# A change to a kernel

A Trainium2 kernel in raw Bass. Each change is traced through the code before it is run; then its result is given, and at the end why.

## The inputs

From the reference program:

~~~python
D_MODEL = 1024
BATCH = 1
SEQ = 256
DEPTH = 2
MIX_WIDTH = D_MODEL
HEAD_DIM = 64
DA_WIDTH = MIX_WIDTH // 2
DA_HEADS = DA_WIDTH // (2 * HEAD_DIM)
SB_WIDTH = MIX_WIDTH - DA_WIDTH
SB_HEADS = SB_WIDTH // HEAD_DIM
ROPE_DIM = HEAD_DIM // 4
ROPE_THETA = 500000.0
Q_BLOCK = 128
N_GROUPS = 4
EXPERTS_PER_GROUP = 8
N_EXPERTS = N_GROUPS * EXPERTS_PER_GROUP
TOP_K_IN_GROUP = 2
EXPERT_FF = D_MODEL // 4
RMS_EPS = 1e-6
PROJ_WIDTH = 3 * DA_WIDTH + 3 * SB_WIDTH
SPLITS = [DA_WIDTH, 2 * DA_WIDTH, 3 * DA_WIDTH, 3 * DA_WIDTH + SB_WIDTH, 3 * DA_WIDTH + 2 * SB_WIDTH]
kernel_name = 'hybrid_diffattn_stickbreak_hmoe'
_drawn_inputs = setup_inputs
def setup_inputs(seed: int = 0) -> dict:
    key = jax.random.key(seed)
    ks = jax.random.split(key, 20)
    L, D = DEPTH, D_MODEL
    f32 = jnp.float32
    def normal(k, shape, scale):
        return jax.random.normal(k, shape, f32) * scale
    def gain(k, shape):
        return 1.0 + 0.02 * jax.random.normal(k, shape, f32)
    return {
        'x': normal(ks[0], (BATCH, SEQ, D), 1.0),
        'norm1_g': gain(ks[1], (L, D)),
        'w_in': normal(ks[2], (L, D, PROJ_WIDTH), D ** -0.5),
        'q_norm_g': gain(ks[3], (L, HEAD_DIM)),
        'k_norm_g': gain(ks[4], (L, HEAD_DIM)),
        'lambda_q1': normal(ks[5], (L, HEAD_DIM), 0.1),
        'lambda_k1': normal(ks[6], (L, HEAD_DIM), 0.1),
        'lambda_q2': normal(ks[7], (L, HEAD_DIM), 0.1),
        'lambda_k2': normal(ks[8], (L, HEAD_DIM), 0.1),
        'da_out_g': gain(ks[9], (L, 2 * HEAD_DIM)),
        'sb_out_g': gain(ks[10], (L, HEAD_DIM)),
        'w_out': normal(ks[11], (L, MIX_WIDTH, D), MIX_WIDTH ** -0.5),
        'norm2_g': gain(ks[12], (L, D)),
        'w_router_group': normal(ks[13], (L, D, N_GROUPS), D ** -0.5),
        'b_router_group': normal(ks[14], (L, N_GROUPS), 0.01),
        'w_router_expert': normal(ks[15], (L, D, N_EXPERTS), D ** -0.5),
        'b_router_expert': normal(ks[16], (L, N_EXPERTS), 0.01),
        'w_gate': normal(ks[17], (L, N_EXPERTS, D, EXPERT_FF), D ** -0.5),
        'w_up': normal(ks[18], (L, N_EXPERTS, D, EXPERT_FF), D ** -0.5),
        'w_down': normal(ks[19], (L, N_EXPERTS, EXPERT_FF, D), EXPERT_FF ** -0.5),
    }
def setup_inputs(seed=0):
    import zlib
    import numpy as np
    out = dict(_drawn_inputs(seed))
    spreads = {}
    factors = {'da_out_g': 2.68,
     'b_router_group': 7.639,
     'b_router_expert': 9.212,
     'sb_out_g': 3.746,
     'norm2_g': 3.092}
    for name, (base, spread) in spreads.items():
        noise = np.random.default_rng([zlib.crc32(name.encode()), seed]).standard_normal(out[name].shape)
        drawn = base * np.exp(spread * noise) if base else spread * noise
        out[name] = jnp.asarray(drawn.astype(out[name].dtype))
    for name, factor in factors.items():
        out[name] = (out[name] * factor).astype(out[name].dtype)
    return out
~~~

## The kernel

This version passes the check below. Parts that the changes do not touch are left out, as marked.

~~~python
import math
from contextlib import ExitStack
import concourse.bass as bass
import numpy as np
from concourse import mybir
F32 = mybir.dt.float32
I32 = mybir.dt.int32
ALU = mybir.AluOpType
ACT = mybir.ActivationFunctionType
AX = mybir.AxisListType
P = 128
D = 1024
SEQ = 256
DEPTH = 2
TT = SEQ // P
KC = D // P
HD = 64
PAIRS = 4
HALF = D // 2
GROUPS, PER_GROUP, EXPERTS = 4, 8, 32
FF = D // 4
FC = FF // P
LANES = 4
SLOTS = P // LANES
ROUNDS = SEQ // SLOTS
SETS = EXPERTS // LANES
ROPE = HD // 8
ROPE_THETA = 500000.0
EPS = 1e-6
SCALE = HD ** -0.5
NEG = -1e30
BIG = 64.0
DA_Q, DA_K, DA_V, SB_Q, SB_K, SB_V = range(6)
ORDER = [DA_Q, DA_K, SB_Q, SB_K, DA_V, SB_V]
BLOCKS = len(ORDER) + 2
SLOTS_W = 6
SIDE = SLOTS_W
UNITS = BLOCKS + EXPERTS
def block_slot(l, i):
    a, b = ((0, 1), (4, 5)) if l % 2 == 0 else ((4, 5), (0, 1))
    return (a + b + (2, 3) + a)[i]
def lane_slot(l, g, j):
    if j < 2:
        return block_slot(l, 2 + j - 2 * (g % 2))
    return SIDE if j == 2 and g % 2 else j
SB_ORDER = [4, 5, 0, 1, 2, 3]
PROJ_BANK = [(4, 5), (6, 7), (4, 5), (6, 7), (4, 5), (4, 5)]
QKT_BANK = [(0, 1), (2, 3), (2, 3), (0, 1)]
DAS_BANK = [(0, 1), (2, 3), (0, 1)]
DAT_BANK = [6, 7, 6]
SB_BANK = [0, 1, 6, 7, 2, 3]
DAO_BANK = [2, 3]
SBO_BANK = [4, 5]
OT_BANK = [(0, 1), (6, 7)]
OP_BANK = [(2, 4), (3, 5)]
SC_BANK = [(6, 7), (4, 5)]
C_ID, C_GE, C_LT, C_ONE, C_MQ, C_MS, C_IOTA, C_REV, C_OFF, C_COS, C_SIN, C_END = np.cumsum(
# ... lines 58 to 76 left out
def decoder(nc, const, x, norm1_g, w_in, q_norm_g, k_norm_g, lambda_q1, lambda_k1, lambda_q2, lambda_k2,
            da_out_g, sb_out_g, w_out, norm2_g, w_router_group, b_router_group, w_router_expert,
            b_router_expert, w_gate, w_up, w_down, out):
    with ExitStack() as ctx:
        def sb(name, shape, dt=F32):
            return ctx.enter_context(nc.sbuf_tensor(name, shape, dt))
        def sem(name):
            return ctx.enter_context(nc.semaphore(name))
        wbuf = sb("wbuf", [P, SLOTS_W + 1, KC * HALF])
        dnbuf = sb("dnbuf", [P, LANES, FC * D])
        x_sb = sb("x_sb", [P, TT, D])
        xn = sb("xn", [P, TT, D])
        hTbuf = sb("hTbuf", [P, KC * SEQ])
        qkT = sb("qkT", [P, 4 * PAIRS * SEQ])
        cst = sb("cst", [P, C_END])
        g1 = sb("g1", [P, D])
        g2 = sb("g2", [P, D])
        wr = sb("wr", [P, KC, GROUPS + EXPERTS])
        br = sb("br", [P, GROUPS + EXPERTS])
        qkg = sb("qkg", [P, 2, HD])
        dag = sb("dag", [P, 2 * HD])
        sbg = sb("sbg", [P, HD])
        lamv = sb("lamv", [P, 4, HD])
        lams = sb("lams", [P, 4])
        ssq = sb("ssq", [P, TT])
        rstd = sb("rstd", [P, TT])
# ... lines 103 to 122 left out
        ident = cst[:, C_ID:C_GE]
# ... lines 124 to 126 left out
        def over(ap, n):
            return ap.unsqueeze(1).broadcast_to([P, n, ap.shape[1]])
        hT = hTbuf[:, :].rearrange("p (k t) -> p k t", k=KC)
# ... lines 130 to 141 left out
        def take(n):
            at[0] += n
            return qkT[:, at[0] - n:at[0]]
# ... lines 145 to 155 left out
        ps = [ctx.enter_context(nc.psum_tensor(f"bank{i}", [P, HALF], F32)) for i in range(8)]
        ident_in, const_in = sem("ident_in"), sem("const_in")
        x_in = [sem(f"x_in{t}") for t in range(TT)]
        g1_in = [sem(f"g1_in{l}") for l in range(DEPTH)]
        par_in = [sem(f"par_in{l}") for l in range(DEPTH)]
        block_in = [sem(f"block_in{i}") for i in range(BLOCKS)]
        block0_rest_in = sem("block0_rest_in")
        gu_in = [[sem(f"gu_in{p}{j}") for j in range(LANES)] for p in range(2)]
        dn_in = [sem(f"dn_in{j}") for j in range(LANES)]
        out_done = sem("out_done")
        norm_r, h_ready = sem("norm_r"), sem("h_ready")
        hT_ps, hT_d, hT_a = sem("hT_ps"), sem("hT_d"), sem("hT_a")
        proj_ps, proj_out, slot_used = sem("proj_ps"), sem("proj_out"), sem("slot_used")
        qk_ss, qk_r, qk_normed = sem("qk_ss"), sem("qk_r"), sem("qk_normed")
        qkT_ps, qkT_d, qkT_a = sem("qkT_ps"), sem("qkT_d"), sem("qkT_a")
        lam_dot, lam_exp = sem("lam_dot"), sem("lam_exp")
        da_ps, da_max, da_exp, da_mix = sem("da_ps"), sem("da_max"), sem("da_exp"), sem("da_mix")
# ... lines 173 to 177 left out
        oproj_ps, x_attn = sem("oproj_ps"), sem("x_attn")
        lg_ps, rt_diff, rt_exp, rt_asg = sem("lg_ps"), sem("rt_diff"), sem("rt_exp"), sem("rt_asg")
        pos_ps, routed = sem("pos_ps"), sem("routed")
        STEPS = ["sel_ready", "selw_ready", "gathered", "selwT_ps", "hg_d", "hg_a", "selwT_out", "gu_ps", "gate_exp",
# ... lines 182 to 184 left out
        x_moe, x_more, x_done = sem("x_moe"), sem("x_more"), sem("x_done")
        dn_used = sem("dn_used")
        PE_MORE = [more[n] for n in ("gathered", "selwT_ps", "gu_ps", "actT_ps", "dn0_ps", "dn1_ps", "sc0_ps", "sc1_ps")]
        ACT_MORE = [more[n] for n in ("hg_a", "gate_exp", "y_a")]
        DVE_MORE = [more[n] for n in ("sel_ready", "selw_ready", "hg_d", "selwT_out", "act_out", "actT_out", "y_d")] + [x_more]
        def bcast(v, n):
            return v.unsqueeze(0).broadcast_to([P, n])
        def params(l):
            yield qkg[:, 0, :], bcast(q_norm_g[l], HD)
            yield qkg[:, 1, :], bcast(k_norm_g[l], HD)
            for n, v in enumerate((lambda_q1, lambda_k1, lambda_q2, lambda_k2)):
                yield lamv[:, n, :], bcast(v[l], HD)
            yield dag[:, :], bcast(da_out_g[l], 2 * HD)
            yield sbg[:, :], bcast(sb_out_g[l], HD)
            yield g2[:, :], bcast(norm2_g[l], D)
            yield wr[:, :, 0:GROUPS], w_router_group[l].rearrange("(p k) n -> p k n", k=KC)
            yield wr[:, :, GROUPS:], w_router_expert[l].rearrange("(p k) n -> p k n", k=KC)
            yield br[:, 0:GROUPS], bcast(b_router_group[l], GROUPS)
            yield br[:, GROUPS:], bcast(b_router_expert[l], EXPERTS)
        N_PAR = 13 * 16
        w_gate_e = w_gate.rearrange("l e (p k) f -> (l e) p (k f)", k=KC)
        w_up_e = w_up.rearrange("l e (p k) f -> (l e) p (k f)", k=KC)
        w_down_e = w_down.rearrange("l e (p c) d -> (l e) p (c d)", c=FC)
        MORE = ROUNDS - 1
        GATHERS = SETS + 1
        def second_round_early(eng, n_set, most, early):
            with eng.If(most > SLOTS):
                early(eng.snap(n_set * MORE + 1))
# ... lines 213 to 234 left out
        def _(sp_):
            def load_block(l, i):
                free = l * UNITS + (-LANES, -LANES, 0, 0, 0, 0, 1, 2)[i]
                if free > 0:
                    sp_.wait_ge(slot_used, free)
                w, c = (w_in, ORDER[i] * HALF) if i < len(ORDER) else (w_out, (i - len(ORDER)) * HALF)
                dst = wbuf[:, block_slot(l, i), :].rearrange("p (k c) -> p k c", k=KC)
                src = w[l, :, c:c + HALF].rearrange("(k p) c -> p k c", p=P)
                if i == 0:
                    sp_.dma_start(dst[:, 0:KC // 2, :], src[:, 0:KC // 2, :]).then_inc(block_in[0], 16)
                    sp_.dma_start(dst[:, KC // 2:, :], src[:, KC // 2:, :]).then_inc(block0_rest_in, 16)
                else:
                    sp_.dma_start(dst, src).then_inc(block_in[i], 16)
            def load_gu(l, g, parity, j):
                e = g * LANES + (l * EXPERTS + j)
                for h, w in enumerate((w_gate_e, w_up_e)):
                    sp_.dma_start(wbuf[:, lane_slot(l, parity, j), h * KC * FF:(h + 1) * KC * FF], w[e])\
                       .then_inc(gu_in[parity][j], 16)
            def load_set(l, g, parity, lanes=(0, 1, 2)):
                sp_.wait_ge(slot_used, g * LANES + (l * UNITS + BLOCKS - LANES))
                for j in lanes:
                    load_gu(l, g, parity, j)
                sp_.wait_ge(slot_used, g * LANES + (l * UNITS + BLOCKS))
                load_gu(l, g, parity, 3)
                sp_.wait_ge(dn_used, g + l * SETS)
                for j in range(LANES):
                    load_dn(l, g, j)
            def load_dn(l, g, j):
                sp_.dma_start(dnbuf[:, j, :], w_down_e[g * LANES + (l * EXPERTS + j)]).then_inc(dn_in[j], 16)
            sp_.dma_start(x_sb[:, 0, :], x[0, 0:P, :]).then_inc(x_in[0], 16)
            sp_.dma_start(g1[:, :], bcast(norm1_g[0], D)).then_inc(g1_in[0], 16)
            sp_.dma_start(ident, const[:, C_ID:C_GE]).then_inc(ident_in, 16)
            sp_.dma_start(x_sb[:, 1, :], x[0, P:2 * P, :]).then_inc(x_in[1], 16)
            for l in range(DEPTH):
                for i in range(BLOCKS):
                    load_block(l, i)
                    if l == 0 and i == 0:
                        sp_.dma_start(cst[:, C_GE:], const[:, C_GE:]).then_inc(const_in, 16)
                        for dst, src in params(0):
                            sp_.dma_start(dst, src).then_inc(par_in[0], 16)
                for j in range(LANES):
                    sp_.wait_ge(slot_used, l * UNITS + 3 + j)
                    load_gu(l, 0, 0, j)
                sp_.wait_ge(o_ready, (l + 1) * TT)
                for j in range(LANES):
                    load_dn(l, 0, j)
                load_gu(l, 1, 1, 2)
                load_set(l, 1, 1, (0, 1))
                with sp_.Fori(1, SETS // 2) as h:
                    load_set(l, sp_.snap(h * 2), 0)
                    load_set(l, sp_.snap(h * 2 + 1), 1)
            sp_.wait_ge(x_done, DEPTH)
            sp_.dma_start(out[0].rearrange("(t p) d -> p t d", p=P), x_sb[:, :, :]).then_inc(out_done, 16)
            sp_.wait_ge(out_done, 16)
        @block.gpsimd
        def _(pool):
            for l in range(1, DEPTH):
                pool.wait_ge(routed, l)
                nc.gpsimd.dma_start(g1[:, :], bcast(norm1_g[l], D)).then_inc(g1_in[l], 16)
                for dst, src in params(l):
                    nc.gpsimd.dma_start(dst, src).then_inc(par_in[l], 16)
        @block.scalar
        def _(act):
            act.preload_act_table_set("natural_log_exp_and_others")
            def scales(out_ap, in_ap, width):
                nc.scalar.activation(out_ap, in_ap, ACT.Ln, bias=EPS, scale=1.0 / width)
                act.drain()
                return nc.scalar.activation(out_ap, out_ap, ACT.Exp, scale=-0.5)
            def norm(l, t):
                nc.scalar.activation(y, x_sb[:, t, :], ACT.Square, accum_out=ssq[:, t:t + 1])
                act.drain()
                scales(rstd[:, t:t + 1], ssq[:, t:t + 1], D).then_inc(norm_r, 1)
            def hT_half(n, t):
                act.wait_ge(hT_ps, n * 2 * TT + 2 * t + 2)
                nc.scalar.copy(hT[:, 4:8, t * P:(t + 1) * P],
                               ps[2 * t + 1][:, :].rearrange("p (k c) -> p k c", k=4)).then_inc(hT_a, 1)
            def proj_tile(l, i, t):
                act.wait_ge(proj_ps, l * 12 + 2 * i + t + 1)
                if i in (2, 3):
                    act.wait_ge(qkT_ps, l * 8 + 2 * (i - 2) + 2)
                dst = stage[:, i % 2, t, :] if i < 4 else v_sb[:, t, i - 4, :]
                nc.scalar.activation(dst, ps[PROJ_BANK[i][t]][:, :], ACT.Copy, scale=rstd[:, t:t + 1]).then_inc(proj_out, 1)
            def proj(l, i):
                for t in range(TT):
                    proj_tile(l, i, t)
            def qk_scale(l, i):
                act.wait_ge(qk_ss, l * 2 + i + 1)
                scales(hr[:, i * 16:i * 16 + 16], hss[:, i * 16:i * 16 + 16], HD).then_inc(qk_r, 1)
            def qkT_half(l, i):
                act.wait_ge(qkT_ps, l * 8 + 2 * i + 2)
                nc.scalar.copy(qk[:, i, :, P:2 * P], ps[QKT_BANK[i][1]][:, :].rearrange("p (a c) -> p a c", a=PAIRS))\
                  .then_inc(qkT_a, 1)
            def softmax_exp(l, u):
                act.wait_ge(da_max, l * 3 + u + 1)
                keys = P if u == 0 else 2 * P
                heads = HALF // keys
                for e in range(2):
                    for h in range(heads):
                        c = e * heads + h
                        s = s_da[:, u, e, h * keys:(h + 1) * keys]
                        last = nc.scalar.activation(s, s, ACT.Exp, bias=dmax[:, u, c:c + 1],
                                                    accum_out=dsum[:, u, c:c + 1])
                act.drain().then_inc(da_exp, 1)
            def softplus_ln(l, ws):
                for w in ws:
                    n = SB_ORDER.index(w)
                    act.wait_ge(sb_abs, l * 6 + n + 1)
                    nc.scalar.activation(sp[w], sp[w], ACT.Exp)
                act.drain()
                for w in ws:
                    nc.scalar.activation(sp[w], sp[w], ACT.Ln, bias=1.0).then_inc(sb_ln, 1)
            def daT_copy(l, u):
                act.wait_ge(daT_ps, l * 3 + u + 1)
                nc.scalar.copy(aT[u], ps[DAT_BANK[u]][:, :].rearrange("p (b c) -> p b c", b=4)).then_inc(daT_out, 1)
            def break_exp(l, w):
                act.wait_ge(sb_arg, l * 6 + SB_ORDER.index(w) + 1)
                nc.scalar.activation(zm[:, w, :], zm[:, w, :], ACT.Exp).then_inc(sb_a, 1)
            def gather_copy(s, n, dst):
                act.wait_ge(s["gathered"], n)
                nc.scalar.copy(dst[:, 4:8, :], ps[1][:, :].rearrange("p (k s) -> p k s", k=4)).then_inc(s["hg_a"], 1)
            def gate(s, n):
                act.wait_ge(s["gu_ps"], n)
                nc.scalar.activation(eg, ps[2][:, 0:FF], ACT.Exp, scale=-1.0).then_inc(s["gate_exp"], 1)
            def y_copy(s, n):
                act.wait_ge(s["dn1_ps"], n)
                nc.scalar.copy(y[:, HALF:], ps[5][:, :]).then_inc(s["y_a"], 1)
            def early(n):
                gather_copy(more, n, hgT_more)
                gate(more, n)
            def late(n):
                y_copy(more, n)
            def whole(n, r):
                early(n)
                late(n)
            for l in range(DEPTH):
                if l == 0:
                    act.wait_ge(x_in[0], 16)
                else:
                    act.wait_ge(x_done, l)
                norm(l, 0)
                hT_half(2 * l, 0)
                if l == 0:
                    act.wait_ge(x_in[1], 16)
                norm(l, 1)
                hT_half(2 * l, 1)
                act.wait_ge(lam_dot, l + 1)
                nc.scalar.activation(lams[:, 2:4], lams[:, 0:2], ACT.Exp).then_inc(lam_exp, 1)
                proj(l, 0)
                qk_scale(l, 0)
                proj(l, 1)
                qk_scale(l, 1)
# ... lines 386 to 410 left out
                for t in range(TT):
                    act.wait_ge(o_ps, l * TT + t + 1)
                    nc.scalar.activation(osq[:, 2 * t, :], ps[DAO_BANK[t]][:, :], ACT.Square)
                    nc.scalar.activation(osq[:, 2 * t + 1, :], ps[SBO_BANK[t]][:, :], ACT.Square)
                    act.drain().then_inc(o_sq, 1)
                    act.wait_ge(o_ss, l * TT + t + 1)
                    scales(oss[:, t, 12:16], oss[:, t, 0:4], 2 * HD)
                    scales(oss[:, t, 16:24], oss[:, t, 4:12], HD)
                    act.drain().then_inc(o_r, 1)
                for t in range(TT):
                    act.wait_ge(oT_ps, l * 4 + 2 * t + 2)
                    nc.scalar.copy(hT[:, 4:8, t * P:(t + 1) * P],
                                   ps[OT_BANK[t][1]][:, :].rearrange("p (k c) -> p k c", k=4)).then_inc(oT_a, 1)
                for t in range(TT):
                    act.wait_ge(x_attn, l * 2 * TT + 2 * (t + 1))
                    norm(l, t)
                    hT_half(2 * l + 1, t)
                act.wait_ge(rt_diff, 2 * l + 1)
                nc.scalar.activation(r4[:, 1], r4[:, 0], ACT.Exp).then_inc(rt_exp, 1)
                act.wait_ge(rt_diff, 2 * l + 2)
                nc.scalar.activation(rs[:, 5, :], rs[:, 4, :], ACT.Exp).then_inc(rt_exp, 1)
                act.wait_ge(routed, l + 1)
                gather_copy(first, l * GATHERS + 1, hgT)
# ... lines 434 to 438 left out
                    y_copy(first, act.snap(g + l * SETS + 1))
                    further_rounds(act, g + l * SETS, most, late, whole, ACT_MORE)
        @block.vector
        def _(dve):
            V = nc.vector
            gap = dve.drain
            def hT_half(n, t):
                dve.wait_ge(hT_ps, n * 2 * TT + 2 * t + 1)
                V.tensor_copy(hT[:, 0:4, t * P:(t + 1) * P],
                              ps[2 * t][:, :].rearrange("p (k c) -> p k c", k=4)).then_inc(hT_d, 1)
            def qk_norm(l, i):
                b = stage[:, i, :, :]
                rows = b.rearrange("p t c -> p (t c)")
                heads = rows.rearrange("p (h c) -> p h c", c=HD)
                dve.wait_ge(proj_out, l * 12 + 2 * i + 2)
                V.tensor_tensor(sq, rows, rows, ALU.mult)
                gap()
                V.tensor_reduce(hss[:, i * 16:i * 16 + 16], sq.rearrange("p (h c) -> p h c", c=HD),
                                AX.X, ALU.add).then_inc(qk_ss, 1)
                dve.wait_ge(qk_r, l * 2 + i + 1)
                V.tensor_tensor(heads, heads, hr[:, i * 16:i * 16 + 16].unsqueeze(2).broadcast_to([P, 16, HD]), ALU.mult)
                gap()
                V.tensor_tensor(heads, heads, over(qkg[:, i, :], 16), ALU.mult)
                gap()
                for t in range(TT):
                    h = b[:, t, :].rearrange("p (h c) -> p h c", c=HD)
                    first, second = h[:, :, 0:ROPE], h[:, :, ROPE:2 * ROPE]
                    cos = over(cst[:, C_COS + t * ROPE:C_COS + (t + 1) * ROPE], 8)
                    sin = over(cst[:, C_SIN + t * ROPE:C_SIN + (t + 1) * ROPE], 8)
                    part = [rope[:, n, t * 8 * ROPE:(t + 1) * 8 * ROPE].rearrange("p (h c) -> p h c", c=ROPE) for n in range(4)]
                    V.tensor_tensor(part[0], first, cos, ALU.mult)
                    V.tensor_tensor(part[1], second, sin, ALU.mult)
                    V.tensor_tensor(part[2], second, cos, ALU.mult)
                    V.tensor_tensor(part[3], first, sin, ALU.mult)
                gap()
                for t in range(TT):
                    h = b[:, t, :].rearrange("p (h c) -> p h c", c=HD)
                    part = [rope[:, n, t * 8 * ROPE:(t + 1) * 8 * ROPE].rearrange("p (h c) -> p h c", c=ROPE) for n in range(4)]
                    V.tensor_tensor(h[:, :, 0:ROPE], part[0], part[1], ALU.subtract)
                    last = V.tensor_tensor(h[:, :, ROPE:2 * ROPE], part[2], part[3], ALU.add)
                gap().then_inc(qk_normed, 1)
            def qkT_half(l, i):
                dve.wait_ge(qkT_ps, l * 8 + 2 * i + 1)
                V.tensor_copy(qk[:, i, :, 0:P], ps[QKT_BANK[i][0]][:, :].rearrange("p (a c) -> p a c", a=PAIRS))\
                 .then_inc(qkT_d, 1)
# ... lines 484 to 512 left out
            def sb_scores(l, ws):
                for w in ws:
                    heads = 4 if w >= 4 else 2
                    mask = cst[:, C_MS:C_MS + (P if w >= 4 else 2 * P)]
                    dve.wait_ge(sb_ps, l * 6 + SB_ORDER.index(w) + 1)
                    V.scalar_tensor_tensor(zm[:, w, :].rearrange("p (h c) -> p h c", h=heads),
                                           ps[SB_BANK[w]][:, :].rearrange("p (h c) -> p h c", h=heads),
                                           SCALE, over(mask, heads), ALU.mult, ALU.add)
                gap()
                for w in ws:
                    V.scalar_tensor_tensor(sp[w], zm[:, w, :], -1.0, zm[:, w, :], ALU.mult, ALU.min).then_inc(sb_abs, 1)
            def sb_softplus(l, ws):
                for w in ws:
                    dve.wait_ge(sb_ln, l * 6 + SB_ORDER.index(w) + 1)
                    V.scalar_tensor_tensor(sp[w], zm[:, w, :], 0.0, sp[w], ALU.max, ALU.add).then_inc(sb_sp, 1)
            def sb_argument(l, w):
                dve.wait_ge(sb_cum, l * 6 + SB_ORDER.index(w) + 1)
                V.tensor_tensor(zm[:, w, :], zm[:, w, :], ps[SB_BANK[w]][:, :], ALU.subtract).then_inc(sb_arg, 1)
            def first_of(onehot, values, top, weights):
                V.tensor_tensor(onehot, values, top.unsqueeze(2).broadcast_to(list(values.shape)), ALU.is_equal)
                gap()
                V.tensor_tensor(onehot, onehot, over(weights, TT), ALU.mult)
                gap()
                V.tensor_reduce(rs[:, 7, :], onehot, AX.X, ALU.max)
                gap()
                V.tensor_tensor(onehot, onehot, rs[:, 7, :].unsqueeze(2).broadcast_to(list(values.shape)), ALU.is_equal)
                gap()
# ... lines 540 to 562 left out
            def gather_copy(s, n, dst, dst_w, bank):
                dve.wait_ge(s["gathered"], n)
                V.tensor_copy(dst[:, 0:4, :], ps[0][:, :].rearrange("p (k s) -> p k s", k=4)).then_inc(s["hg_d"], 1)
                dve.wait_ge(s["selwT_ps"], n)
                V.tensor_copy(dst_w.rearrange("p t s -> p (t s)"), ps[bank][:, 0:TT * P]).then_inc(s["selwT_out"], 1)
            def activate(s, n):
                dve.wait_ge(s["gate_exp"], n)
                V.tensor_scalar(rg, eg, 1.0, None, ALU.add)
                gap()
                V.reciprocal(rg, rg)
                gap()
                V.tensor_tensor(tg, ps[2][:, 0:FF], rg, ALU.mult)
                gap()
                V.tensor_tensor(act_sb.rearrange("p (c f) -> p f c", c=FC),
                                ps[2][:, FF:2 * FF].rearrange("p (f c) -> p f c", c=FC),
                                tg.rearrange("p (f c) -> p f c", c=FC), ALU.mult).then_inc(s["act_out"], 1)
            def act_copy(s, n):
                dve.wait_ge(s["actT_ps"], n)
                V.tensor_copy(actT.rearrange("p c s -> p (c s)"), ps[3][:, 0:FF]).then_inc(s["actT_out"], 1)
            def into_x(s, n, done):
                dve.wait_ge(s["dn0_ps"], n)
                V.tensor_copy(y[:, 0:HALF], ps[4][:, :]).then_inc(s["y_d"], 1)
                for t in range(TT):
                    dve.wait_ge(s[f"sc{t}_ps"], n)
                    for h in range(2):
                        c = slice(h * HALF, (h + 1) * HALF)
                        V.tensor_tensor(x_sb[:, t, c], x_sb[:, t, c], ps[SC_BANK[t][h]][:, :], ALU.add)
                gap().then_inc(done, 1)
# ... lines 591 to 598 left out
                def early(m, r=1):
                    select(more, g, r)
                    gather_copy(more, m, hgT_more, selwT_more, 7)
                    activate(more, m)
                def late(m):
                    act_copy(more, m)
                    into_x(more, m, x_more)
                def whole(m, r):
                    early(m, r)
                    late(m)
# ... lines 609 to 613 left out
            V.memset(pos[:, :, EXPERTS:], -1.0)
            V.memset(wgt[:, :, EXPERTS:], 0.0)
            for l in range(DEPTH):
                lam_init = 0.8 - 0.6 * math.exp(-0.3 * l)
                dve.wait_ge(g1_in[l], 16)
                for t in range(TT):
                    if l == 0:
                        dve.wait_ge(x_in[t], 16)
                    V.tensor_tensor(xn[:, t, :], x_sb[:, t, :], g1[:, :], ALU.mult).then_inc(h_ready, 1)
                for t in range(TT):
                    hT_half(2 * l, t)
                if l == 0:
                    dve.wait_ge(const_in, 16)
                dve.wait_ge(par_in[l], N_PAR)
                prod = sq[:, 0:2 * HD].rearrange("p (n c) -> p n c", n=2)
                V.tensor_tensor(prod, lamv[:, 0:4:2, :], lamv[:, 1:4:2, :], ALU.mult)
                gap()
# ... lines 631 to 674 left out
                for t in range(TT):
                    for h in range(2):
                        dve.wait_ge(oproj_ps, l * 4 + 2 * t + h + 1)
                        c = slice(h * HALF, (h + 1) * HALF)
                        V.tensor_tensor(x_sb[:, t, c], x_sb[:, t, c], ps[OP_BANK[t][h]][:, :], ALU.add).then_inc(x_attn, 1)
                        if t == 1 and h == 0:
                            hT_half(2 * l + 1, 0)
                    gap()
                    V.tensor_tensor(xn[:, t, :].rearrange("p (k c) -> p c k", k=KC),
                                    x_sb[:, t, :].rearrange("p (c k) -> p c k", k=KC),
                                    g2[:, :].rearrange("p (c k) -> p c k", k=KC), ALU.mult).then_inc(h_ready, 1)
                hT_half(2 * l + 1, 1)
                dve.wait_ge(hT_ps, (2 * l + 2) * 2 * TT)
                for t in range(TT):
                    dve.wait_ge(norm_r, 4 * l + 2 + t + 1)
                    V.tensor_scalar(xn[:, t, :], xn[:, t, :], rstd[:, t:t + 1], None, ALU.mult)
                dve.wait_ge(lg_ps, l + 1)
                for t in range(TT):
                    V.scalar_tensor_tensor(lg[:, t, :], ps[4][:, t * 64:t * 64 + GROUPS + EXPERTS], rstd[:, t:t + 1],
                                           br[:, :], ALU.mult, ALU.add)
                gap()
                gl, el = lg[:, :, 0:GROUPS], lg[:, :, GROUPS:]
                V.tensor_reduce(rs[:, 0, :], gl, AX.X, ALU.max)
                gap()
                V.tensor_tensor(r4[:, 0], gl, rs[:, 0, :].unsqueeze(2).broadcast_to([P, TT, GROUPS]), ALU.subtract).then_inc(rt_diff, 1)
                first_of(r4[:, 2], gl, rs[:, 0, :], cst[:, C_REV:C_REV + GROUPS])
                V.tensor_scalar(r4[:, 3], r4[:, 2], -NEG, NEG, ALU.mult, ALU.add)
# ... lines 702 to 744 left out
                with dve.Fori(0, SETS // 2) as pair:
                    for parity in range(2):
                        expert_set(l, dve.snap(pair * 2 + parity), parity)
                gap().then_inc(x_done, 1)
        @block.tensor
        def _(pe):
            MM, TR = nc.tensor.matmul, nc.tensor.transpose
            def transpose_x(n, t):
                pe.wait_ge(h_ready, n * TT + t + 1)
                for k in range(KC):
                    last = TR(ps[2 * t + k // 4][:, (k % 4) * P:(k % 4 + 1) * P], xn[:, t, k * P:(k + 1) * P], ident)
                    if k % 4 == 3:
                        last.then_inc(hT_ps, 1)
            def block_of(l, i):
                return wbuf[:, block_slot(l, i), :].rearrange("p (k c) -> p k c", k=KC)
            def proj_tile(l, i, t):
                if t == 0:
                    pe.wait_ge(block_in[i], (l + 1) * 16)
                if i == 0:
                    pe.wait_ge(hT_d, 2 * l * TT + t + 1)
                    pe.wait_ge(hT_a, 2 * l * TT + t + 1)
                if i >= 2:
                    before = i - 1 if i == 5 else i - 2
                    pe.wait_ge(proj_out, l * 12 + 2 * before + t + 1)
                w = block_of(l, i)
                for k in range(KC):
                    if i == 0 and k == KC // 2:
                        pe.wait_ge(block0_rest_in, (l + 1) * 16)
                    last = MM(ps[PROJ_BANK[i][t]][:, :], hT[:, k, t * P:(t + 1) * P], w[:, k, :],
                              start=(k == 0), stop=(k == KC - 1))
                last.then_inc(proj_ps, 1)
                if t == TT - 1:
                    pe.drain().then_inc(slot_used, 1)
            def proj(l, i):
                for t in range(TT):
                    proj_tile(l, i, t)
            def transpose_qk(l, i):
                if i < 2:
                    pe.wait_ge(qk_normed, l * 2 + i + 1)
                else:
                    pe.wait_ge(proj_out, l * 12 + 2 * i + 2)
                if i == 0:
                    pe.wait_ge(hT_a, 2 * l * TT + TT)
                    pe.wait_ge(hT_d, 2 * l * TT + TT)
                if i >= 2:
                    pe.wait_ge(da_max, l * 3 + i)
                for t in range(TT):
                    for a in range(PAIRS):
                        last = TR(ps[QKT_BANK[i][t]][:, a * P:(a + 1) * P], stage[:, i % 2, t, a * P:(a + 1) * P], ident)
                    last.then_inc(qkT_ps, 1)
            def da_scores(l, u):
                keys = P if u == 0 else 2 * P
                heads = HALF // keys
                q0 = 0 if u == 0 else P
                a0 = 2 if u == 2 else 0
                for h in range(heads):
                    for e in range(2):
                        rows = slice(e * HD, (e + 1) * HD)
                        last = MM(ps[DAS_BANK[u][e]][:, h * keys:(h + 1) * keys], qk[rows, 0, a0 + h, q0:q0 + P],
                                  qk[rows, 1, a0 + h, 0:keys], start=True, stop=True)
                pe.drain().then_inc(da_ps, 1)
# ... lines 806 to 816 left out
            def da_transpose(l, u):
                pe.wait_ge(da_mix, l * 3 + u + 1)
                for b in range(4):
                    last = TR(ps[DAT_BANK[u]][:, b * P:(b + 1) * P], s_da[:, u, 0, b * P:(b + 1) * P], ident)
                last.then_inc(daT_ps, 1)
            def cumulate(l, w):
                pe.wait_ge(sb_sp, l * 6 + SB_ORDER.index(w) + 1)
                MM(ps[SB_BANK[w]][:, :], tri_ge, sp[w], start=True, stop=(w >= 4))
                if w < 4:
                    MM(ps[SB_BANK[w]][:, :].rearrange("p (h q) -> p h q", h=2)[:, :, P:], ones,
                       sp[4 + w % 2][:, (w // 2) * 2 * P:(w // 2 + 1) * 2 * P].rearrange("p (h q) -> p h q", h=2),
                       start=False, stop=True)
                pe.drain().then_inc(sb_cum, 1)
            def router(l, t):
                pe.wait_ge(hT_d, (2 * l + 1) * TT + t + 1)
                pe.wait_ge(hT_a, (2 * l + 1) * TT + t + 1)
                for k in range(KC):
                    last = MM(ps[4][:, t * 64:t * 64 + GROUPS + EXPERTS], hT[:, k, t * P:(t + 1) * P], wr[:, k, :],
                              start=(k == 0), stop=(k == KC - 1))
                if t == TT - 1:
                    last.then_inc(lg_ps, 1)
            def ranks(l):
                pe.wait_ge(rt_asg, 2 * l + 1)
                MM(ps[5][:, 0:TT * EXPERTS], tri_lt, asg[:, 0:TT, :], start=True, stop=False)
                MM(ps[5][:, EXPERTS:2 * EXPERTS], ones, asg[:, 0, :], start=False, stop=True)
                pe.wait_ge(rt_asg, 2 * l + 2)
                MM(ps[5][:, 2 * EXPERTS:3 * EXPERTS], ones, asg[:, TT, :], start=True, stop=True).then_inc(pos_ps, 1)
            def gather(s, n):
                pe.wait_ge(s["sel_ready"], n)
                for k in range(KC):
                    for t in range(TT):
                        last = MM(ps[k // 4][:, (k % 4) * P:(k % 4 + 1) * P], xn[:, t, k * P:(k + 1) * P], sel[:, t, :],
                                  start=(t == 0), stop=(t == TT - 1))
                last.then_inc(s["gathered"], 1)
            def transpose_weights(s, n, bank):
                pe.wait_ge(s["selw_ready"], n)
                for t in range(TT):
                    last = TR(ps[bank][:, t * P:(t + 1) * P], selw[:, t, :], ident)
                last.then_inc(s["selwT_ps"], 1)
            def gate_up(s, n, src, slots):
                pe.wait_ge(s["hg_d"], n)
                pe.wait_ge(s["hg_a"], n)
                for k in range(KC):
                    for j in range(LANES):
                        w = wbuf[:, slots[j], :].rearrange("p (a k f) -> p a k f", a=2, k=KC)
                        MM(ps[2][j * SLOTS:(j + 1) * SLOTS, :].rearrange("p (a f) -> p a f", a=2),
                           src[:, k, j * SLOTS:(j + 1) * SLOTS], w[:, :, k, :], start=(k == 0), stop=(k == KC - 1))
                pe.drain().then_inc(s["gu_ps"], 1)
            def transpose_act(s, n):
                pe.wait_ge(s["act_out"], n)
                for c in range(FC):
                    last = TR(ps[3][:, c * P:(c + 1) * P], act_sb[:, c * P:(c + 1) * P], ident)
                last.then_inc(s["actT_ps"], 1)
                pe.wait_ge(s["actT_out"], n)
            def down(s):
                for h in range(2):
                    for c in range(FC):
                        for j in range(LANES):
                            MM(ps[4 + h][j * SLOTS:(j + 1) * SLOTS, :], actT[:, c, j * SLOTS:(j + 1) * SLOTS],
                               dnbuf[:, j, c * D + h * HALF:c * D + (h + 1) * HALF], start=(c == 0), stop=(c == FC - 1))
                    pe.drain().then_inc(s[f"dn{h}_ps"], 1)
            def scatter(s, n, weights):
                pe.wait_ge(s["y_d"], n)
                pe.wait_ge(s["y_a"], n)
                for t in range(TT):
                    for h in range(2):
                        last = MM(ps[SC_BANK[t][h]][:, :], weights[:, t, :], y[:, h * HALF:(h + 1) * HALF], start=True, stop=True)
                    last.then_inc(s[f"sc{t}_ps"], 1)
# ... lines 885 to 899 left out
                def early(m):
                    pe.wait_ge(first["hg_d"], g + (l * GATHERS + 2))
                    pe.wait_ge(first["hg_a"], g + (l * GATHERS + 2))
                    gather(more, m)
                    transpose_weights(more, m, 7)
                    gate_up(more, m, hgT_more, slots)
                    pe.wait_ge(more["selwT_out"], m)
                    with pe.If(most <= 2 * SLOTS):
                        pe.sem_inc(slot_used, LANES)
                def late(m):
                    transpose_act(more, m)
                    pe.wait_ge(x_moe, g + (l * SETS + 2))
                    down(more)
                    with pe.If(most <= 2 * SLOTS):
                        pe.sem_inc(dn_used, 1)
                    pe.wait_ge(more["selwT_out"], m)
                    scatter(more, m, selwT_more)
                def whole(m, r):
                    pe.wait_ge(x_more, m)
                    gather(more, m)
                    transpose_weights(more, m, 7)
                    gate_up(more, m, hgT_more, slots)
                    transpose_act(more, m)
                    down(more)
                    pe.wait_ge(more["selwT_out"], m)
                    scatter(more, m, selwT_more)
# ... lines 926 to 931 left out
                pe.wait_ge(first["selwT_out"], g + (l * GATHERS + 2))
                scatter(first, n, selwT2[parity])
                further_rounds(pe, g + l * SETS, most, late, whole, PE_MORE)
                with pe.If(most > 2 * SLOTS):
                    pe.sem_inc(slot_used, LANES)
                    pe.sem_inc(dn_used, 1)
            pe.wait_ge(ident_in, 16)
            for l in range(DEPTH):
                for t in range(TT):
                    transpose_x(2 * l, t)
                proj(l, 0)
                proj(l, 1)
                transpose_qk(l, 0)
                proj(l, 2)
                transpose_qk(l, 1)
                pe.wait_ge(qkT_d, l * 4 + 2)
# ... lines 948 to 980 left out
                for t in range(TT):
# ... lines 982 to 988 left out
                    for hh in range(2 * PAIRS):
# ... lines 990 to 994 left out
                        if t == 1:
                            MM(ps[SBO_BANK[t]][:, cols], zm[:, 4 + e, a * P:(a + 1) * P], v_sb[:, 1, 1, cols],
                               start=False, stop=True)
                    pe.drain().then_inc(o_ps, 1)
                for t in range(TT):
                    pe.wait_ge(o_ready, l * TT + t + 1)
                    for k in range(KC):
                        last = TR(ps[OT_BANK[t][k // 4]][:, (k % 4) * P:(k % 4 + 1) * P], xn[:, t, k * P:(k + 1) * P], ident)
                        if k % 4 == 3:
                            last.then_inc(oT_ps, 1)
                    pe.wait_ge(oT_d, l * TT + t + 1)
                    pe.wait_ge(oT_a, l * TT + t + 1)
                    for h in range(2):
                        if t == 1 and h == 1:
                            transpose_x(2 * l + 1, 0)
                        i = len(ORDER) + h
                        pe.wait_ge(block_in[i], (l + 1) * 16)
                        w = block_of(l, i)
                        for k in range(KC):
                            last = MM(ps[OP_BANK[t][h]][:, :], hT[:, k, t * P:(t + 1) * P], w[:, k, :],
                                      start=(k == 0), stop=(k == KC - 1))
                        last.then_inc(oproj_ps, 1)
                        if t == 1:
                            pe.drain().then_inc(slot_used, 1)
                router(l, 0)
                transpose_x(2 * l + 1, 1)
                router(l, 1)
                ranks(l)
                pe.wait_ge(routed, l + 1)
                gather(first, l * GATHERS + 1)
                transpose_weights(first, l * GATHERS + 1, 6)
                pe.wait_ge(first["selwT_out"], l * GATHERS + 1)
# ... lines 1027 to 1029 left out
NAMES = ["x", "norm1_g", "w_in", "q_norm_g", "k_norm_g", "lambda_q1", "lambda_k1", "lambda_q2", "lambda_k2",
         "da_out_g", "sb_out_g", "w_out", "norm2_g", "w_router_group", "b_router_group", "w_router_expert",
         "b_router_expert", "w_gate", "w_up", "w_down"]
def kernel(**inputs):
    import concourse.bacc as bacc
    from concourse.bass_utils import run_bass_kernel_spmd
    nc = bacc.Bacc("TRN2", target_bir_lowering=False, num_devices=1)
    arrays = {"in_const": shape_constants()}
    arrays |= {f"in_{n}": np.ascontiguousarray(inputs[n]) for n in NAMES}
    aps = [nc.dram_tensor(n, a.shape, mybir.dt.from_np(a.dtype), kind="ExternalInput").ap() for n, a in arrays.items()]
    out = nc.dram_tensor("out_0", (1, SEQ, D), F32, kind="ExternalOutput").ap()
    decoder(nc, *aps, out)
    return run_bass_kernel_spmd(nc, [arrays], core_ids=[0]).results[0]["out_0"]
~~~

## The check

Each version is built for the chip and then run in the instruction-level simulator with its race detector on. The run must end, and the outputs must be finite and agree with the reference within bounds. A version can fail by a data race, a semaphore race, a deadlock, NaN or inf, wrong values, a read of memory that it has not written, or a refusal by the build. The simulator fills memory that was never written with NaN and refuses most reads of bytes that still belong to an earlier tile.

## Change 1, to the kernel above

~~~diff
--- before.py
+++ after.py
@@ -89,7 +89,8 @@
         hTbuf = sb("hTbuf", [P, KC * SEQ])
         qkT = sb("qkT", [P, 4 * PAIRS * SEQ])
         cst = sb("cst", [P, C_END])
-        g1 = sb("g1", [P, D])
+        g1T = sb("g1T", [P, KC])
+        g2T = sb("g2T", [P, KC])
         g2 = sb("g2", [P, D])
         wr = sb("wr", [P, KC, GROUPS + EXPERTS])
         br = sb("br", [P, GROUPS + EXPERTS])
@@ -163,7 +164,7 @@
         gu_in = [[sem(f"gu_in{p}{j}") for j in range(LANES)] for p in range(2)]
         dn_in = [sem(f"dn_in{j}") for j in range(LANES)]
         out_done = sem("out_done")
-        norm_r, h_ready = sem("norm_r"), sem("h_ready")
+        norm_r = sem("norm_r")
         hT_ps, hT_d, hT_a = sem("hT_ps"), sem("hT_d"), sem("hT_a")
         proj_ps, proj_out, slot_used = sem("proj_ps"), sem("proj_out"), sem("slot_used")
         qk_ss, qk_r, qk_normed = sem("qk_ss"), sem("qk_r"), sem("qk_normed")
@@ -189,6 +190,8 @@
         DVE_MORE = [more[n] for n in ("sel_ready", "selw_ready", "hg_d", "selwT_out", "act_out", "actT_out", "y_d")] + [x_more]
         def bcast(v, n):
             return v.unsqueeze(0).broadcast_to([P, n])
+        def gain1(l):
+            return norm1_g[l].rearrange("(p k) -> p k", k=KC)
         def params(l):
             yield qkg[:, 0, :], bcast(q_norm_g[l], HD)
             yield qkg[:, 1, :], bcast(k_norm_g[l], HD)
@@ -197,11 +200,12 @@
             yield dag[:, :], bcast(da_out_g[l], 2 * HD)
             yield sbg[:, :], bcast(sb_out_g[l], HD)
             yield g2[:, :], bcast(norm2_g[l], D)
+            yield g2T[:, :], norm2_g[l].rearrange("(p k) -> p k", k=KC)
             yield wr[:, :, 0:GROUPS], w_router_group[l].rearrange("(p k) n -> p k n", k=KC)
             yield wr[:, :, GROUPS:], w_router_expert[l].rearrange("(p k) n -> p k n", k=KC)
             yield br[:, 0:GROUPS], bcast(b_router_group[l], GROUPS)
             yield br[:, GROUPS:], bcast(b_router_expert[l], EXPERTS)
-        N_PAR = 13 * 16
+        N_PAR = 14 * 16
         w_gate_e = w_gate.rearrange("l e (p k) f -> (l e) p (k f)", k=KC)
         w_up_e = w_up.rearrange("l e (p k) f -> (l e) p (k f)", k=KC)
         w_down_e = w_down.rearrange("l e (p c) d -> (l e) p (c d)", c=FC)
@@ -239,7 +243,7 @@
                     sp_.wait_ge(slot_used, free)
                 w, c = (w_in, ORDER[i] * HALF) if i < len(ORDER) else (w_out, (i - len(ORDER)) * HALF)
                 dst = wbuf[:, block_slot(l, i), :].rearrange("p (k c) -> p k c", k=KC)
-                src = w[l, :, c:c + HALF].rearrange("(k p) c -> p k c", p=P)
+                src = w[l, :, c:c + HALF].rearrange("(p k) c -> p k c" if i < len(ORDER) else "(k p) c -> p k c", p=P)
                 if i == 0:
                     sp_.dma_start(dst[:, 0:KC // 2, :], src[:, 0:KC // 2, :]).then_inc(block_in[0], 16)
                     sp_.dma_start(dst[:, KC // 2:, :], src[:, KC // 2:, :]).then_inc(block0_rest_in, 16)
@@ -262,8 +266,8 @@
             def load_dn(l, g, j):
                 sp_.dma_start(dnbuf[:, j, :], w_down_e[g * LANES + (l * EXPERTS + j)]).then_inc(dn_in[j], 16)
             sp_.dma_start(x_sb[:, 0, :], x[0, 0:P, :]).then_inc(x_in[0], 16)
-            sp_.dma_start(g1[:, :], bcast(norm1_g[0], D)).then_inc(g1_in[0], 16)
             sp_.dma_start(ident, const[:, C_ID:C_GE]).then_inc(ident_in, 16)
+            sp_.dma_start(g1T[:, :], gain1(0)).then_inc(g1_in[0], 16)
             sp_.dma_start(x_sb[:, 1, :], x[0, P:2 * P, :]).then_inc(x_in[1], 16)
             for l in range(DEPTH):
                 for i in range(BLOCKS):
@@ -290,7 +294,7 @@
         def _(pool):
             for l in range(1, DEPTH):
                 pool.wait_ge(routed, l)
-                nc.gpsimd.dma_start(g1[:, :], bcast(norm1_g[l], D)).then_inc(g1_in[l], 16)
+                nc.gpsimd.dma_start(g1T[:, :], gain1(l)).then_inc(g1_in[l], 16)
                 for dst, src in params(l):
                     nc.gpsimd.dma_start(dst, src).then_inc(par_in[l], 16)
         @block.scalar
@@ -304,10 +308,12 @@
                 nc.scalar.activation(y, x_sb[:, t, :], ACT.Square, accum_out=ssq[:, t:t + 1])
                 act.drain()
                 scales(rstd[:, t:t + 1], ssq[:, t:t + 1], D).then_inc(norm_r, 1)
-            def hT_half(n, t):
+            def hT_half(n, t, gain):
                 act.wait_ge(hT_ps, n * 2 * TT + 2 * t + 2)
-                nc.scalar.copy(hT[:, 4:8, t * P:(t + 1) * P],
-                               ps[2 * t + 1][:, :].rearrange("p (k c) -> p k c", k=4)).then_inc(hT_a, 1)
+                for k in range(4):
+                    last = nc.scalar.activation(hT[:, 4 + k, t * P:(t + 1) * P], ps[2 * t + 1][:, k * P:(k + 1) * P],
+                                                ACT.Copy, scale=gain[:, 4 + k:5 + k])
+                last.then_inc(hT_a, 1)
             def proj_tile(l, i, t):
                 act.wait_ge(proj_ps, l * 12 + 2 * i + t + 1)
                 if i in (2, 3):
@@ -367,16 +373,15 @@
                 early(n)
                 late(n)
             for l in range(DEPTH):
-                if l == 0:
-                    act.wait_ge(x_in[0], 16)
-                else:
-                    act.wait_ge(x_done, l)
-                norm(l, 0)
-                hT_half(2 * l, 0)
-                if l == 0:
-                    act.wait_ge(x_in[1], 16)
-                norm(l, 1)
-                hT_half(2 * l, 1)
+                act.wait_ge(g1_in[l], 16)
+                for t in range(TT):
+                    hT_half(2 * l, t, g1T)
+                for t in range(TT):
+                    if l == 0:
+                        act.wait_ge(x_in[t], 16)
+                    else:
+                        act.wait_ge(x_done, l)
+                    norm(l, t)
                 act.wait_ge(lam_dot, l + 1)
                 nc.scalar.activation(lams[:, 2:4], lams[:, 0:2], ACT.Exp).then_inc(lam_exp, 1)
                 proj(l, 0)
@@ -421,10 +426,11 @@
                     act.wait_ge(oT_ps, l * 4 + 2 * t + 2)
                     nc.scalar.copy(hT[:, 4:8, t * P:(t + 1) * P],
                                    ps[OT_BANK[t][1]][:, :].rearrange("p (k c) -> p k c", k=4)).then_inc(oT_a, 1)
+                act.wait_ge(par_in[l], N_PAR)
                 for t in range(TT):
                     act.wait_ge(x_attn, l * 2 * TT + 2 * (t + 1))
+                    hT_half(2 * l + 1, t, g2T)
                     norm(l, t)
-                    hT_half(2 * l + 1, t)
                 act.wait_ge(rt_diff, 2 * l + 1)
                 nc.scalar.activation(r4[:, 1], r4[:, 0], ACT.Exp).then_inc(rt_exp, 1)
                 act.wait_ge(rt_diff, 2 * l + 2)
@@ -442,10 +448,10 @@
         def _(dve):
             V = nc.vector
             gap = dve.drain
-            def hT_half(n, t):
+            def hT_half(n, t, gain):
                 dve.wait_ge(hT_ps, n * 2 * TT + 2 * t + 1)
-                V.tensor_copy(hT[:, 0:4, t * P:(t + 1) * P],
-                              ps[2 * t][:, :].rearrange("p (k c) -> p k c", k=4)).then_inc(hT_d, 1)
+                V.tensor_tensor(hT[:, 0:4, t * P:(t + 1) * P], ps[2 * t][:, :].rearrange("p (k c) -> p k c", k=4),
+                                gain[:, 0:4].unsqueeze(2).broadcast_to([P, 4, P]), ALU.mult).then_inc(hT_d, 1)
             def qk_norm(l, i):
                 b = stage[:, i, :, :]
                 rows = b.rearrange("p t c -> p (t c)")
@@ -617,11 +623,7 @@
                 lam_init = 0.8 - 0.6 * math.exp(-0.3 * l)
                 dve.wait_ge(g1_in[l], 16)
                 for t in range(TT):
-                    if l == 0:
-                        dve.wait_ge(x_in[t], 16)
-                    V.tensor_tensor(xn[:, t, :], x_sb[:, t, :], g1[:, :], ALU.mult).then_inc(h_ready, 1)
-                for t in range(TT):
-                    hT_half(2 * l, t)
+                    hT_half(2 * l, t, g1T)
                 if l == 0:
                     dve.wait_ge(const_in, 16)
                 dve.wait_ge(par_in[l], N_PAR)
@@ -678,16 +680,13 @@
                         c = slice(h * HALF, (h + 1) * HALF)
                         V.tensor_tensor(x_sb[:, t, c], x_sb[:, t, c], ps[OP_BANK[t][h]][:, :], ALU.add).then_inc(x_attn, 1)
                         if t == 1 and h == 0:
-                            hT_half(2 * l + 1, 0)
-                    gap()
-                    V.tensor_tensor(xn[:, t, :].rearrange("p (k c) -> p c k", k=KC),
-                                    x_sb[:, t, :].rearrange("p (c k) -> p c k", k=KC),
-                                    g2[:, :].rearrange("p (c k) -> p c k", k=KC), ALU.mult).then_inc(h_ready, 1)
-                hT_half(2 * l + 1, 1)
-                dve.wait_ge(hT_ps, (2 * l + 2) * 2 * TT)
+                            hT_half(2 * l + 1, 0, g2T)
+                hT_half(2 * l + 1, 1, g2T)
                 for t in range(TT):
                     dve.wait_ge(norm_r, 4 * l + 2 + t + 1)
-                    V.tensor_scalar(xn[:, t, :], xn[:, t, :], rstd[:, t:t + 1], None, ALU.mult)
+                    V.scalar_tensor_tensor(xn[:, t, :].rearrange("p (k c) -> p c k", k=KC),
+                                           x_sb[:, t, :].rearrange("p (c k) -> p c k", k=KC), rstd[:, t:t + 1],
+                                           g2[:, :].rearrange("p (c k) -> p c k", k=KC), ALU.mult, ALU.mult)
                 dve.wait_ge(lg_ps, l + 1)
                 for t in range(TT):
                     V.scalar_tensor_tensor(lg[:, t, :], ps[4][:, t * 64:t * 64 + GROUPS + EXPERTS], rstd[:, t:t + 1],
@@ -749,10 +748,9 @@
         @block.tensor
         def _(pe):
             MM, TR = nc.tensor.matmul, nc.tensor.transpose
-            def transpose_x(n, t):
-                pe.wait_ge(h_ready, n * TT + t + 1)
+            def transpose_x(t):
                 for k in range(KC):
-                    last = TR(ps[2 * t + k // 4][:, (k % 4) * P:(k % 4 + 1) * P], xn[:, t, k * P:(k + 1) * P], ident)
+                    last = TR(ps[2 * t + k // 4][:, (k % 4) * P:(k % 4 + 1) * P], x_chunked[:, t, k, :], ident)
                     if k % 4 == 3:
                         last.then_inc(hT_ps, 1)
             def block_of(l, i):
@@ -935,10 +933,15 @@
                 with pe.If(most > 2 * SLOTS):
                     pe.sem_inc(slot_used, LANES)
                     pe.sem_inc(dn_used, 1)
+            x_chunked = x_sb[:, :, :].rearrange("p t (c k) -> p t k c", k=KC)
             pe.wait_ge(ident_in, 16)
             for l in range(DEPTH):
-                for t in range(TT):
-                    transpose_x(2 * l, t)
+                if l > 0:
+                    pe.wait_ge(x_done, l)
+                for t in range(TT):
+                    if l == 0:
+                        pe.wait_ge(x_in[t], 16)
+                    transpose_x(t)
                 proj(l, 0)
                 proj(l, 1)
                 transpose_qk(l, 0)
@@ -1006,7 +1009,8 @@
                     pe.wait_ge(oT_a, l * TT + t + 1)
                     for h in range(2):
                         if t == 1 and h == 1:
-                            transpose_x(2 * l + 1, 0)
+                            pe.wait_ge(x_attn, l * 2 * TT + 2)
+                            transpose_x(0)
                         i = len(ORDER) + h
                         pe.wait_ge(block_in[i], (l + 1) * 16)
                         w = block_of(l, i)
@@ -1017,7 +1021,8 @@
                         if t == 1:
                             pe.drain().then_inc(slot_used, 1)
                 router(l, 0)
-                transpose_x(2 * l + 1, 1)
+                pe.wait_ge(x_attn, l * 2 * TT + 4)
+                transpose_x(1)
                 router(l, 1)
                 ranks(l)
                 pe.wait_ge(routed, l + 1)
~~~

### Trace

1. Hunks, in order.
- SBUF: `g1` [P, 1024] goes; `g1T` and `g2T`, each [P, 8], arrive.
- Semaphore `h_ready` goes.
- `gain1(l)` views norm1_g as "(p k) -> p k"; `params` gains `g2T`; `N_PAR` becomes 14*16.
- `load_block`: w_in rows become "(p k)"; w_out stays "(k p)".
- SP and Pool queues load `g1T` instead of `g1`.
- ACT `hT_half`: four Copies scaled by `gain[:, 4 + k:5 + k]`, one `hT_a` increment.
- ACT layer start: both `hT_half` calls now precede both `norm` calls.
- ACT mid-layer: wait on `par_in`; `hT_half` before `norm`.
- DVE `hT_half`: multiply by the broadcast gain.
- DVE layer start: the x*g1 products and `x_in` waits go.
- DVE mid-layer: a gap, a product and a `hT_ps` wait go; one scalar_tensor_tensor makes `xn`.
- PE `transpose_x(t)` reads a strided view of `x_sb`, gated by `x_in`, `x_done` or `x_attn`.

2. Feature order. `x_chunked` is "p t (c k) -> p t k c", so chunk k places feature 8c+k on partition c. For k=0 these are 0, 8, ..., 1016; for k=7 they are 7, ..., 1023. `g1T[c, k]` holds feature 8c+k, and w_in "(p k)" puts row 8p+k at [p, k]. The three agree. `wr` was already "(p k)". The attention output is still transposed from contiguous 128-column chunks, matching w_out "(k p)". `xn` takes x[8c+k]*rstd*g2[8c+k] at column 128k+c, the same layout and value as before.

3. Is each new operand legal? The transpose input has a 32-byte element step in SBUF and its partitions in dim 0. ACT Copy with a [P,1] `scale` is the form used with `rstd`. DVE `hT_half` has one PSUM and one SBUF input. `par_in` gets 14 DMAs of 16 = 224 = `N_PAR`. SBUF shrinks: 4096 bytes go, 64 arrive.

4. Who fills the gains first? ACT and DVE each wait `g1_in[l]` >= 16 before `g1T`. DVE waits `par_in[l]` early in the layer, and ACT does so before `g2T`. For l=1 the Pool reload waits `routed` >= 1. The layer-0 ACT reads of `g2T` precede `norm_r`, for which DVE waits before routing. The reload cannot overtake them.

5. Does PE read x after it is final? At l=0 `x_in[t]` >= 16 gates each tile; at l=1 `x_done` >= 1 does. Mid-layer, `x_attn` gains four per layer: tile 0 needs 4l+2, tile 1 needs 4l+4, matching the waits. DVE reaches count 2 after `oproj_ps` 2, before PE needs it, so no cycle forms. ACT now gives `hT_a` before the mid-layer norm, so `router(l, 0)` is not held up.

6. PSUM mid-layer. `transpose_x(0)` fills banks 0 and 1, last read by the oT copies, which `oT_d` and `oT_a` cover. Router tile 0 uses bank 4, consumed at `x_attn` 2. `transpose_x(1)` fills banks 2 and 3, consumed at `x_attn` 1 and 3, under its wait for 4. All are covered.

7. Does the removed gap leave DVE reading x too early? Its scalar_tensor_tensor reads `x_sb[:, t, :]`, which DVE added to. The adds increment `x_attn`; ACT waits 4l+2(t+1) and then increments `norm_r`; DVE waits 4l+2+t+1. That chain goes through another engine and orders the read. The removed `hT_ps` wait guarded transposes of `xn`, which no longer happen in this phase. The attention transposes of `xn` precede `oproj_ps`, so that overwrite is safe too.

8. The moved `norm` has an ACT reader of its own: `proj_tile` uses `scale=rstd[:, t:t + 1]`. What orders the writes before it? For t=0 the last Exp of `scales` writes `rstd[:, 0:1]`; then `norm(l, 1)` runs Square, `act.drain()`, Ln, `act.drain()`, Exp. Those drains close column 0.

9. Column 1 is written by the final Exp of `norm(l, 1)`, which has only `.then_inc(norm_r, 1)` after it. The ACT sequence that follows is: wait `lam_dot`; Exp on `lams`; wait `proj_ps` >= 12l+1; Copy with column 0; wait `proj_ps` >= 12l+2; Copy with column 1. No drain stands between write and read.

10. Could one of those waits carry the order? `lam_dot` comes from DVE work on `lamv` after `hT_half`, `const_in` and `par_in`; the printed lines show no `norm_r` wait there. `proj_ps` comes from PE, whose `proj_tile(l, 0, t)` waits `block_in`, `hT_d`, `hT_a` and `block0_rest_in`. At l=0, `hT_a` 1 and 2 now come from copies issued before either norm. PE can reach `proj_ps` 2 while column 1 is unwritten. The only printed waits on `norm_r` are DVE's, much later. At l=1 the same holds: `hT_a` reaches its counts before the norms.

11. What held this in the old order? There `hT_half(2 * l, 1)` followed `norm(l, 1)`, so its `hT_a` increment came from a later ACT instruction. PE waited for it and ACT waited for PE's `proj_ps`. The move breaks that round trip.

12. Does ACT's queue order close it? The Trainium skill's page on PSUM calls ScalarE's queue strict FIFO, which speaks of issue. Its VectorE page reports that, without a semaphore, a ScalarE accumulator output used as the next op's `scale` is read stale, though an intervening op removed the staleness in the measured DVE case. Here two activations intervene (on `lams`, and the column-0 Copy), so stale values are less likely. They are neither a drain nor a semaphore edge, however, and a race detector concerned with ordering edges finds none from write to read. `scales` and `softplus_ln` drain between ACT write and read.

13. Remaining places. The `y` scratch in `norm` at l=1 follows `x_done`. Transposes at l=1 into banks 0 to 3 also follow `x_done`. The interior of `expert_set` and `further_rounds` is partly left out; nothing changed there.

14. Weighing. Layout, gains, counts and banks hold, and no deadlock cycle appears. The one fault is `rstd[:, 1:2]`, written by the last Exp of `norm(l, 1)` and read on ACT by `proj_tile(l, 0, 1)` with neither drain nor semaphore path. It is met in layer 0 on every schedule. The expected first failure is a data race there; the doubt is whether the two intervening activations count as ordering.

Verdict before the run: it fails with a data race (chance of passing: 27 in 100).

### Result

The version failed with a data race.

~~~text
RaceCondition: Single-core race (core 0)
READ(rstd) without proper synchronization with prior op WRITE(rstd) which is Activation instruction #14, but this READ is only synchronized with Activation instructions through #13.
Prior Instruction I-411 : ACT Activation out=[dt.float32@rstd_set+1:[[2, 128], [1, 1]]] in=[dt.float32@rstd_set+1:[[2, 128], [1, 1]], 0, -0.5, 0] func=ActivationFunctionType.Exp  update:S[norm_r]++1
Current Instruction I-417 : ACT Activation wait:S[proj_ps]>=2 out=[dt.float32@wbuf_set+25088:[[28672, 128], [1, 512]]] in=[dt.float32@bank5_set:[[512, 128], [1, 512]], 0, dt.float32@rstd_set+1:[[2, 128], [1, 1]], 0] func=ActivationFunctionType.Copy  update:S[proj_out]++1
~~~

## Trying a fix

Steps 9 to 11 of the trace found this. Activation #14, I-411, is the last Exp of `norm(l, 1)`; I-417 is `proj_tile(l, 0, 1)`, which waits `proj_ps` >= 2. A drain after both norms supplies the missing order at every later `scale=rstd[:, t:t + 1]`.

~~~diff
--- before.py
+++ after.py
@@ -383,4 +383,5 @@
                         act.wait_ge(x_done, l)
                     norm(l, t)
+                act.drain()
                 act.wait_ge(lam_dot, l + 1)
                 nc.scalar.activation(lams[:, 2:4], lams[:, 0:2], ACT.Exp).then_inc(lam_exp, 1)
~~~

The drain follows the last Exp of `norm(l, 1)` and precedes every `proj_tile`, in both layers, as the drains inside `norm` already order `ssq` and `rstd`. It alters no count and waits for no other engine, so it adds no deadlock. The mid-layer `rstd` readers are on DVE behind `norm_r`. What remains is a hidden fault later on, in the mid-layer transposes of `x_sb` or an alias in left-out lines; steps 5 to 7 make that unlikely. Chance of passing: 87 in 100.

The patched version passed the check.

The pass confirms that one drain between the two norms and the first `proj_tile` supplies the missing order, and that no later fault stops this check; the patched version was not run on a chip. It cures the fault. A drain ending `norm` would give the same order. The change itself is kept whole.

## Why change 1 failed

The rule comes from the message and the repair: this same-engine read after write needs a drain between the two, or a semaphore path to the read that starts at the write itself or at a later compute instruction of the same engine. Before the change, `hT_half(2 * l, 1)` after `norm(l, 1)` gave that path through PE and back.

On a chip harm is unclear. The VectorE page reports a ScalarE accumulator output read stale as the next op's `scale`, and one intervening DVE op removing staleness; here two ACT activations intervene. Not run.

The trace in hindsight. The forecast of a data race was right. Steps 9 to 11 decided it, and they hold: the named pair is exactly theirs.

The result settles the doubt of step 14: two intervening activations do not count as ordering for the checker. It does not settle step 12's point about staleness on a chip. Step 13 leaves the interiors of `expert_set` and `further_rounds` partly unseen. The trace named no second fault, and the patched version, which adds one drain, showed none in this check.

To carry over. When a move puts a write after instructions that formerly followed it and gave a semaphore increment, check each reader of the result on the same engine. It still needs a drain between write and read, or a semaphore path that starts at the write or at a later compute instruction of that engine and ends in a wait before the read.
